# Transformer trunk: gated recurrence, grouped attention with compressed keys, pooling, gated merge

A Trainium2 kernel in raw Bass, and a series of changes to it. Each change is traced through the code, then its result is given.

The kernel streams weight slabs through `W`; the scalar engine makes the high part `WH`, the vector engine the low part `WL`, and the PE forms each product from three matmuls per chunk `k` into PSUM bank `s % 2`. Beside the slab of step `s`, the `mix(s)` of the scalar engine, the vector engine and the PE runs a piece of other work: a gated recurrence over eight heads from step `U0`, compressed-key attention from `CK`, sixteen attention heads from `H0`, and a pooling branch. The recurrence builds per-level factors in `QK`, scores in banks 2 to 5, masked scores in `PM` and values in bank 6. Many buffers are views of `R` and are reused by later stages. Counting semaphores order everything, and per-engine chains (`link`) order dependent instructions on one engine.

## The inputs

The reference program's inputs, by name, type and shape:

~~~text
x: float32 [1, 256, 1024]
pre_norm: float32 [1, 1024]
w_in: float32 [1, 1024, 12848]
cmp_pe_k: float32 [1, 32, 64]
cmp_pe_v: float32 [1, 32, 64]
cmp_w_k: float32 [1, 32, 64, 64]
cmp_w_v: float32 [1, 32, 64, 64]
pool_w: float32 [1, 4, 256, 256]
pool_scale: float32 [1, 1024]
hgrn_lb_logits: float32 [1, 1024]
hgrn_norm: float32 [1, 1024]
w_branch: float32 [1, 3, 1024, 1024]
w_out: float32 [1, 1024, 1024]
post_norm: float32 [1, 1024]
~~~

## The kernel

This version passes the check below. Parts that the changes do not touch are left out, as marked.

~~~python
from contextlib import ExitStack
import concourse.bass as bass
from concourse import mybir
F32 = mybir.dt.float32
F32R = mybir.dt.float32r
BF16 = mybir.dt.bfloat16
ALU = mybir.AluOpType
ACT = mybir.ActivationFunctionType
AX_X = mybir.AxisListType.X
P = 128
D = 1024
T = 256
KC = D // P
TT = T // P
SLAB = 256
HEADS, HEAD, GROUPS = 16, 64, 4
HPG = HEADS // GROUPS
CB, CS = 32, 16
NCMP = (T - CB) // CS + 1
SCALE = HEAD ** -0.5
HG = 8
EPS = 1e-6
WINDOWS = (2, 4, 8, 16)
LEVELS = (128, 64, 32, 16, 8, 4, 2, 1)
C_Q, C_KC, C_VC, C_KS, C_VS, C_KW, C_VW = 0, 1024, 1280, 1536, 1792, 2048, 2304
C_GATE, C_ASILU, C_BV, C_BSILU = 2560, 2608, 3632, 4656
C_HQ, C_HF, C_HI, C_CSILU, C_MERGE = 5680, 6704, 7728, 8752, 9776
GATES = 3 * HEADS
K_MASK, K_ID, K_ONE = 0, 448, 576
K_CAUSAL, K_CMASK, K_VALID, K_COUNT = 704, 832, 862, 864
K_ROWS = 928
K_ALL = 932
V_PRE, V_LB, V_HN, V_PS, V_PEK, V_PEV = 0, 8, 16, 24, 32, 64
V_ALL = 96
# ... lines 35 to 49 left out
SLABS = plan_slabs()
NS = len(SLABS)
WHERE = {(s[0], s[1]) + tuple(s[4:]): i for i, s in enumerate(SLABS)}
TOKEN_MAJOR = ("hv", "vs", "vw", "gate", "out")
BY_ACT = ("f", "bv", "silu", "merge", "out")
BY_DVE = ("hq", "hv", "kc", "vc", "ks", "kw", "vs", "vw", "gate", "q", "silu", "branch", "out")
ACT_READS = [sum(x[0] in BY_ACT for x in SLABS[:i + 1]) for i in range(NS)]
DVE_READS = [sum(x[0] in BY_DVE for x in SLABS[:i + 1]) for i in range(NS)]
U0 = 9
CK, CV, SC, TURN = 27, 28, 29, 31
H0 = 30
G0 = 33
NU = HG * TT
def trunk(nc, x, small, consts, w_in, cmp_w, pool_w, w_branch, w_out, post_norm, out):
    ctx = ExitStack()
    with ctx:
        def sb(name, shape, dt=F32):
            return ctx.enter_context(nc.sbuf_tensor(name, shape, dt))
        def sem(name):
            return ctx.enter_context(nc.semaphore(name))
        ps = ctx.enter_context(nc.psum_tensor("ps", [P, 8, 512], F32))
        ps_flat = ps[:].rearrange("p a b -> p (a b)")
        W = sb("W", [P, 3, KC, SLAB])
        WH = sb("WH", [P, 3, KC, SLAB], F32R)
        WL = sb("WL", [P, 2, KC, SLAB], F32R)
# ... lines 75 to 78 left out
        R = sb("R", [P, 8, 2048])
        OC = sb("OC", [P, HG, T])
        PM = sb("PM", [P, 2, 704])
        CP = sb("CP", [P, 2048])
        KD = sb("KD", [P, 2, GROUPS, T])
        VV = sb("VV", [P, 2, TT, SLAB])
        CVD = sb("CVD", [P, 4, GROUPS * HEAD])
        CKD = sb("CKD", [P, GROUPS, 16])
        TG = sb("TG", [P, 2, 512])
        K = sb("K", [P, K_ALL])
        V = sb("V", [P, V_ALL])
        IB = sb("IB", [P, P], BF16)
        MB = sb("MB", [P, P], BF16)
        GT = sb("GT", [P, TT, GATES])
        st = sb("st", [P, 176])
        HK = R[:, 0, :].rearrange("p (h t) -> p h t", h=HG)
        HA = R[:, 1, :].rearrange("p (h t) -> p h t", h=HG)
        HQ = R[:, 2, :].rearrange("p (h t) -> p h t", h=HG)
        HV = R[:, 3, :].rearrange("p (i n) -> p i n", i=TT)
        QK = [R[:, 4 + 2 * b:6 + 2 * b, :].rearrange("p a (l h t) -> p (a l) h t", h=2, t=T) for b in range(2)]
# ... lines 99 to 101 left out
        BV = HA
        PP = R[:, 2, 0:1536].rearrange("p (a n) -> p a n", a=2)
        M = R[:, 3, :].rearrange("p (c t) -> p c t", c=KC)
        WC = [R[:, 4 + 2 * b:6 + 2 * b, :].rearrange("p a (k n) -> p (a k) n", n=P) for b in range(2)]
        OA = R[:, 4, :].rearrange("p (c t) -> p c t", c=KC)
        PW = R[:, 5, :].rearrange("p (g k n) -> p g k n", g=4, k=2)
        MX = R[:, 6, :].rearrange("p (c t) -> p c t", c=KC)
        WA = R[:, 7, 0:512].rearrange("p (c t) -> p c t", c=2)
        WB = R[:, 7, 512:1024].rearrange("p (c t) -> p c t", c=2)
        BR = R[:, 7, 1024:2048].rearrange("p (a n) -> p a n", a=2)
        BR2 = R[:, 3, 0:1024].rearrange("p (a n) -> p a n", a=2)
        XR = R[:, 0, :].rearrange("p (i n) -> p i n", i=TT)
        POST = R[:, 1, 0:D]
        Y = R[:, 4, :].rearrange("p (i n) -> p i n", i=TT)
        OUT = R[:, 6, :].rearrange("p (i n) -> p i n", i=TT)
        SQ = TG[:, 0, 0:T]
        LR = TG[:, 0, T:2 * T]
        RS = TG[:, 1, 0:T]
        PTS = PM[:].rearrange("p a b -> p (a b)")[:, 0:768]
        U = PM[:].rearrange("p a b -> p (a b)")[:, 768:1280]
        cpe = CP[:, 0:1920].rearrange("p (v k g c) -> p v k g c", v=2, k=CB, g=2)
        cvT = R[:, 7, 0:256].rearrange("p (g i c) -> p g i c", g=2, i=4)
        SM = CP[:, 1024:1504].rearrange("p (i h c) -> p i h c", i=TT, h=HEADS)
        PC = CP[:, 0:1024].rearrange("p (i h c) -> p i h c", i=TT, h=HEADS)
        PCT = CP[:, 1024:2048].rearrange("p (g t) -> p g t", g=GROUPS)
# ... lines 127 to 167 left out
        def slab_source(s):
            kind, n, w, col = SLABS[s][:4]
            src = {"in": w_in[0], "out": w_out[0]}.get(w)
            if src is None:
                src = w_branch[0, w]
            width = GATES if kind == "gate" else SLAB
            return src[:, col:col + width].rearrange("(k p) n -> p k n", p=P), width
        def width(s):
            return GATES if SLABS[s][0] == "gate" else SLAB
        def bank(s):
            return ps[:, s % 2, :]
        def head(h):
            return h // 2, h % 2, h // HPG
        block = ctx.enter_context(nc.Block())
        @block.sync
        def _(sp):
            def load_slab(s):
                if s >= 3:
                    sp.wait_ge(s_lo, s - 2)
                src, n = slab_source(s)
                sp.dma_start(W[:, s % 3, :, 0:n], src).then_inc(s_land[s % 3], 16)
# ... lines 189 to 193 left out
            for s in range(NS):
# ... lines 195 to 212 left out
                if s == NS - 8:
                    sp.wait_ge(s_as, HEADS)
                    sp.wait_ge(s_pool, 4)
                    sp.dma_start(XR, x[0].rearrange("(i p) n -> p i n", p=P)).then_inc(s_xr, 16)
                    sp.dma_start(POST, post_norm.to_broadcast((P, D))).then_inc(s_post, 16)
# ... lines 218 to 222 left out
        def _(pool):
            chain = [0]
            def link(ins):
                chain[0] += 1
                ins.then_inc(s_pc, 1)
                pool.wait_ge(s_pc, chain[0])
            for p in range(4):
                pool.wait_ge(s_scan, p + 1)
                if p >= 2:
                    pool.wait_ge(s_hp, 4 * (p - 1))
                else:
                    pool.wait_ge(s_xn, 2)
                    pool.wait_ge(s_xt, 4)
                a2 = HA[:, 2 * p:2 * p + 2, :].rearrange("p h t -> p (h t)")
                for i, b in enumerate(LEVELS):
                    n = 2 * T // (2 * b)
                    av = a2.rearrange("p (n w) -> p n w", w=2 * b)
                    dv = QK[p % 2][:, i].rearrange("p h t -> p (h t)").rearrange("p (n w) -> p n w", w=2 * b)
                    edge = av[:, :, b - 1:b].to_broadcast((P, n, b))
                    last = pool.tensor_tensor(dv[:, :, 0:b], edge, av[:, :, 0:b], ALU.subtract)
                    if i:
                        last = pool.tensor_tensor(dv[:, :, b:2 * b], av[:, :, b:2 * b], edge, ALU.subtract)
                last.then_inc(s_sub, 1)
            for a in range(2):
                pool.wait_ge(s_hp, 12 + 4 * a)
                pool.wait_ge(s_sub, 4)
                if a:
                    pool.wait_ge(s_zero, 2)
                pool.memset(WC[a][0:64, :, 64:128], 0.0).then_inc(s_zero, 1)
                pool.wait_ge(s_zero, 2 * a + 1)
                pool.memset(WC[a][64:128, :, 0:64], 0.0).then_inc(s_zero, 1)
            pool.wait_ge(s_zero, 4)
            pool.wait_ge(s_cpe, 3)
            def pool_group(g):
                w = WINDOWS[g]
                src = BV[:, 2 * g:2 * g + 2, :]
                if g == 0:
                    pool.wait_ge(s_read_a, ACT_READS[WHERE[("bv", 3)]])
                else:
                    pool.wait_ge(s_pool, g)
                cur, sh, flip = src, 1, 0
                while sh < w:
                    dst = (WA, WB)[flip]
                    link(pool.tensor_tensor(dst[:, :, sh:T], cur[:, :, sh:T], cur[:, :, 0:T - sh], ALU.add))
                    link(pool.tensor_copy(dst[:, :, 0:sh], cur[:, :, 0:sh]))
                    cur, sh, flip = dst, sh * 2, 1 - flip
                dst = (WA, WB)[flip]
                link(pool.tensor_scalar(dst, cur, 1.0 / w, None, ALU.mult))
                cnt = K[:, K_COUNT + 16 * g:K_COUNT + 16 * g + w].rearrange("p (a n) -> p a n", a=1)
                link(pool.tensor_tensor(dst[:, :, 0:w], cur[:, :, 0:w], cnt.to_broadcast((P, 2, w)), ALU.mult))
                pool.tensor_tensor(src, dst, src, ALU.subtract).then_inc(s_pool, 1)
            def scale_head(h):
                pool.wait_ge(s_aw, h + 1)
                w = st_w[:, h % 2]
                pp = PP[:, h % 2]
                for j in range(2):
                    pool.tensor_scalar(pp[:, 256 * j:256 * j + 256], pp[:, 256 * j:256 * j + 256],
                                       w[:, j:j + 1], None, ALU.mult)
                for j in range(2):
                    last = pool.tensor_scalar(pp[:, 512 + 128 * j:640 + 128 * j], pp[:, 512 + 128 * j:640 + 128 * j],
                                              w[:, 2 + j:3 + j], None, ALU.mult)
                last.then_inc(s_scl, 1)
            def add_merged(b, n):
                k = 4 * (2 - b) + n
                pool.wait_ge(s_read_v, DVE_READS[WHERE[("branch", n, b)]])
                m = M[:, 2 * n:2 * n + 2, :].rearrange("p c t -> p (c t)")
                if b < 2:
                    pool.wait_ge(s_madd, k - 3)
                    pool.tensor_tensor(m, m, U, ALU.add).then_inc(s_madd, 1)
                else:
                    pool.tensor_copy(m, U).then_inc(s_madd, 1)
            for s in range(H0, NS):
                if H0 <= s < H0 + HEADS:
# ... lines 296 to 301 left out
        def _(act):
            chain = [0]
            def link(ins):
                chain[0] += 1
                ins.then_inc(s_ac, 1)
                act.wait_ge(s_ac, chain[0])
            def hi(s):
                act.wait_ge(s_land[s % 3], 16 * (s // 3 + 1))
                if s >= 3:
                    act.wait_ge(s_prod, s - 2)
                n = width(s)
                act.activation(WH[:, s % 3, :, 0:n], W[:, s % 3, :, 0:n], ACT.Copy).then_inc(s_hi, 1)
            def mix(s):
                if s == U0 - 5:
                    for p in range(4):
                        act.wait_ge(s_fk, p + 1)
                        f = OC[:, 2 * p:2 * p + 2, :]
                        act.activation(f, f, ACT.Ln).then_inc(s_ln, 1)
                for p in range(4):
                    if s == U0 - 3 + 4 * p:
                        act.wait_ge(s_sub, p + 1)
                        act.wait_ge(s_scan, p + 1)
                        q = QK[p % 2]
                        act.activation(q[:, 0, :, P:T], HA[:, 2 * p:2 * p + 2, P:T], ACT.Exp)
                        act.activation(q[:, 0, :, 0:P], q[:, 0, :, 0:P], ACT.Exp)
                        act.activation(q[:, 1:8].rearrange("p l h t -> p (l h t)"),
                                       q[:, 1:8].rearrange("p l h t -> p (l h t)"), ACT.Exp).then_inc(s_hexp, 1)
                for h in range(HG):
                    if s == U0 + 2 + 2 * h:
                        act.wait_ge(s_hoc, h + 1)
                        act.activation(SQ, OC[:, h, :], ACT.Square).then_inc(s_hsq, 1)
                    if s == U0 + 3 + 2 * h:
                        act.wait_ge(s_hss, h + 1)
                        if h:
                            act.wait_ge(s_hn, h)
                        link(act.activation(LR, ps[:, 7, 0:T], ACT.Ln, scale=1.0 / P, bias=st_eps))
                        act.activation(RS, LR, ACT.Exp, scale=-0.5).then_inc(s_hrs, 1)
                if s == CK:
                    act.wait_ge(s_read_v, DVE_READS[WHERE[("gate", 0)]])
                    act.activation(GT[:], GT[:], ACT.Tanh, scale=0.5).then_inc(s_gt, 1)
                if s == CV:
                    act.wait_ge(s_ck, 1)
                    kd = CKD[:].rearrange("p (c g) n -> p c g n", g=2)
                    act.dma_start(kd[64:128, :, 0, 0:NCMP], kd[0:64, :, 0, 0:NCMP]).then_inc(s_dup[2], 16)
                    act.dma_start(kd[0:64, :, 1, 0:NCMP], kd[64:128, :, 1, 0:NCMP]).then_inc(s_dup[2], 16)
                if s == SC:
                    act.wait_ge(s_csm, 1)
                    sm = SM.rearrange("p i h c -> p (i h c)")
                    act.activation(sm, sm, ACT.Exp).then_inc(s_cexp, 1)
                if s == TURN:
                    act.wait_ge(s_cpe, 5)
                    act.activation(PCT[:, 0:2].rearrange("p g t -> p (g t)"), ps[:, 6, :],
                                   ACT.Copy).then_inc(s_pct_a, 1)
                h = s - H0
                if 0 <= h < HEADS:
                    act.wait_ge(s_nb, h + 1)
                    if h >= 2:
                        act.wait_ge(s_at, h - 1)
                    pp, nb, sm = PP[:, h % 2], st_nb[:, h % 2], st_sum[:, h % 2]
                    for j in range(2):
                        act.activation(pp[:, 256 * j:256 * j + 256], ps[:, 2, 256 * j:256 * j + 256], ACT.Exp,
                                       bias=nb[:, j:j + 1], scale=SCALE, accum_out=sm[:, j:j + 1])
                    for j in range(2):
                        last = act.activation(pp[:, 512 + 128 * j:640 + 128 * j], ps[:, 3, 128 * j:128 * j + 128],
                                              ACT.Exp, bias=nb[:, 2 + j:3 + j], scale=SCALE,
# ... lines 367 to 378 left out
                if s >= 1 and SLABS[s - 1][0] == "silu":
# ... lines 380 to 382 left out
                    if b < 2:
                        act.wait_ge(s_prod, WHERE[("branch", 3, b + 1)] + 1)
                    act.activation(bH[:, 2 * n:2 * n + 2, :].rearrange("p c t -> p (c t)"), (BR2 if k < 4 else BR)[:, k % 2, :],
                                   ACT.Copy).then_inc(s_bhi, 1)
                if SLABS[s][0] == "out":
                    for n in ((0, 1, 2, 3) if SLABS[s][1] == 0 else ()):
                        merged_hi(n)
            def merged_hi(n):
                act.wait_ge(s_madd, 9 + n)
                act.wait_ge(s_prod, WHERE[("merge", 3, 0)] + 1)
                act.activation(hH[:, 2 * n:2 * n + 2, :].rearrange("p c t -> p (c t)"),
                               M[:, 2 * n:2 * n + 2, :].rearrange("p c t -> p (c t)"),
                               ACT.Copy, scale=0.5).then_inc(s_mhi, 1)
            def read(s):
# ... lines 397 to 407 left out
                elif kind in ("silu", "merge"):
                    if s == WHERE[("silu", 0, 2)]:
                        act.wait_ge(s_hn, HG)
                    if s >= WHERE[("silu", 2, 2)]:
                        act.wait_ge(s_read_v, DVE_READS[s - 1] - (0 if SLABS[s - 1][0] == "branch" else 1))
                    act.activation(TG[:, tslot(s), :], bank(s), ACT.Tanh, scale=0.5).then_inc(s_read_a, 1)
                else:
# ... lines 415 to 443 left out
        def _(dve):
            chain = [0]
            def link(ins):
                chain[0] += 1
                ins.then_inc(s_dc, 1)
                dve.wait_ge(s_dc, chain[0])
            def lo(s):
                dve.wait_ge(s_hi, s + 1)
                if s >= 2:
                    dve.wait_ge(s_prod, s - 1)
                n = width(s)
                dve.tensor_tensor(WL[:, s % 2, :, 0:n], W[:, s % 3, :, 0:n], WH[:, s % 3, :, 0:n],
                                  ALU.subtract).then_inc(s_lo, 1)
            def forget(p):
                dve.wait_ge(s_read_a, ACT_READS[WHERE[("f", p)]])
                for h in range(2 * p, 2 * p + 2):
                    last = dve.tensor_scalar(OC[:, h, :], OC[:, h, :], st_lb[:, 4, h:h + 1], st_lb[:, 3, h:h + 1],
                                             ALU.mult, ALU.add)
                link(last)
                link(dve.tensor_scalar(HK[:, 2 * p:2 * p + 2, :], OC[:, 2 * p:2 * p + 2, :], -1.0, 1.0,
                                       ALU.mult, ALU.add))
                dve.tensor_scalar(OC[:, 2 * p:2 * p + 2, :], OC[:, 2 * p:2 * p + 2, :], 1e-18, None,
                                  ALU.max).then_inc(s_fk, 1)
            def mix(s):
                if 1 <= s <= 4:
                    forget(s - 1)
                if s in (4, 5, 6, 7):
                    p = s - 4
                    dve.wait_ge(s_ln, p + 1)
                    for h in range(2 * p, 2 * p + 2):
                        for i in range(TT):
                            last = dve.tensor_tensor_scan(HA[:, h, i * P:(i + 1) * P], ones,
                                                          OC[:, h, i * P:(i + 1) * P], 0.0, ALU.mult, ALU.add)
                    last.then_inc(s_scan, 1)
                u = s - U0
                if 0 <= u < NU:
                    dve.wait_ge(s_hp, u + 1)
                    if u >= 2:
                        dve.wait_ge(s_hpv, u - 1)
                    b0 = 2 + 2 * (u % 2)
                    n = 576 if u % 2 == 0 else 704
                    dve.tensor_tensor(PM[:, u % 2, 0:n], ps_flat[:, 512 * b0:512 * b0 + n], K[:, 0:n],
                                      ALU.mult).then_inc(s_hmask, 1)
                for h in range(HG):
                    if s == U0 + 2 + 2 * h:
                        dve.wait_ge(s_hpv, 2 * h + 2)
                        dve.tensor_copy(OC[:, h, :], ps[:, 6, 0:T]).then_inc(s_hoc, 1)
                    if s == U0 + 3 + 2 * h:
                        dve.wait_ge(s_hrs, h + 1)
                        dve.scalar_tensor_tensor(out=OC[:, h, :], in0=OC[:, h, :], scalar=st_hn[:, h:h + 1], in1=RS,
                                                 op0=ALU.mult, op1=ALU.mult).then_inc(s_hn, 1)
                for p in range(4):
                    if s in (U0 - 2 + 4 * p, U0 - 1 + 4 * p):
                        part = s - (U0 - 2 + 4 * p)
                        dve.wait_ge(s_hexp, p + 1)
                        kk = HK[:, 2 * p:2 * p + 2, :].rearrange("p h t -> p (h t)")
                        qq = HQ[:, 2 * p:2 * p + 2, :].rearrange("p h t -> p (h t)")
                        for i in range(4 * part, 4 * part + 4):
                            b = LEVELS[i]
                            ev = QK[p % 2][:, i].rearrange("p h t -> p (h t)").rearrange("p (n w) -> p n w", w=2 * b)
                            kv = kk.rearrange("p (n w) -> p n w", w=2 * b)
                            qv = qq.rearrange("p (n w) -> p n w", w=2 * b)
                            dve.tensor_tensor(ev[:, :, 0:b], ev[:, :, 0:b], kv[:, :, 0:b], ALU.mult)
                            last = dve.tensor_tensor(ev[:, :, b:2 * b], ev[:, :, b:2 * b], qv[:, :, b:2 * b], ALU.mult)
                        link(last)
                        if part:
                            last = dve.tensor_tensor(qq, qq, kk, ALU.mult)
                            last.then_inc(s_hmul, 1)
                if s == CK:
                    dve.wait_ge(s_cpe, 1)
                    ckd = CKD[:].rearrange("p (c g) n -> p c g n", g=2)
                    pk = ps[:, 7, 0:30].rearrange("p (g c) -> p g c", g=2)
                    dve.tensor_copy(ckd[0:64, :, 0, 0:15], pk[0:64])
                    dve.tensor_copy(ckd[64:128, :, 1, 0:15], pk[64:128]).then_inc(s_ck, 1)
                if s == CV:
                    dve.wait_ge(s_cpe, 2)
                    pv = ps[:, 7, 0:30].rearrange("p (g c) -> p g c", g=2)
                    link(dve.memset(R[:, 7, 0:256], 0.0))
                    for g in range(2):
                        last = dve.tensor_copy(cvT[:, g, :, 0:15],
                                               pv[:, g:g + 1, :].to_broadcast((P, 4, NCMP)))
                    last.then_inc(s_cv, 1)
                    link(dve.memset(PC.rearrange("p i h c -> p (i h c)"), 0.0))
                    dve.wait_ge(s_gt, 1)
                    dve.tensor_scalar(GT[:], GT[:], 1.0, 0.5, ALU.add, ALU.mult).then_inc(s_gg, 1)
                if s == SC:
                    dve.wait_ge(s_cpe, 4)
                    for i, hh in ((i, hh) for i in range(TT) for hh in range(2)):
# ... lines 532 to 534 left out
                        last = dve.scalar_tensor_tensor(out=sm, in0=sc[:, :, 0:NCMP], scalar=SCALE,
                                                        in1=cm.to_broadcast((P, HEADS // 2, NCMP)),
                                                        op0=ALU.mult, op1=ALU.add)
                    link(last)
                    smf = SM.rearrange("p i h c -> p (i h) c")
                    link(dve.tensor_reduce(st_mx, smf, AX_X, ALU.max))
                    mxv = st_mx.rearrange("p (h c) -> p h c", c=1)
                    dve.tensor_tensor(smf, smf, mxv.to_broadcast((P, 32, NCMP)), ALU.subtract).then_inc(s_csm, 1)
# ... lines 543 to 546 left out
                if s == SC + 1:
                    dve.wait_ge(s_cexp, 1)
                    dve.wait_ge(s_gg, 1)
                    smf = SM.rearrange("p i h c -> p (i h) c")
                    link(dve.tensor_reduce(st_cs, smf, AX_X, ALU.add))
                    link(dve.tensor_scalar(st_cs, st_cs, 1e-30, None, ALU.max))
                    link(dve.reciprocal(st_cs, st_cs))
                    for i in range(TT):
# ... lines 555 to 563 left out
                if s == TURN:
                    dve.wait_ge(s_cpe, 5)
                    dve.tensor_copy(PCT[:, 2:4].rearrange("p g t -> p (g t)"), ps[:, 7, :]).then_inc(s_pct, 1)
                h = s - H0
                if 0 <= h < HEADS:
# ... lines 569 to 580 left out
                if 0 <= g < 4:
                    dve.wait_ge(s_pmix, g + 1)
                    for c in range(2):
                        last = dve.tensor_scalar(MX[:, 2 * g + c, :], ps[:, 7, 256 * c:256 * c + 256],
# ... lines 585 to 601 left out
            def late(s):
                h = s - H0
                if 0 <= h < HEADS:
                    dve.wait_ge(s_exp, h + 1)
                    if h >= 2:
                        dve.wait_ge(s_scl, h - 1)
                    w = st_w[:, h % 2]
                    link(dve.tensor_scalar(w, st_sum[:, h % 2], 1e-30, None, ALU.max))
                    link(dve.reciprocal(w, w))
                    dve.tensor_tensor(w[:, 0:2], w[:, 0:2], GT[:, 1, 3 * h + 1:3 * h + 3], ALU.mult)
                    dve.tensor_tensor(w[:, 2:4], w[:, 2:4], GT[:, 0, 3 * h + 1:3 * h + 3], ALU.mult)\
                        .then_inc(s_aw, 1)
            def read(s):
# ... lines 615 to 618 left out
                if kind in ("silu", "branch", "out"):
                    dve.wait_ge(s_read_a, ACT_READS[s if kind != "branch" else s - 1])
                b = bank(s)
                b2 = b.rearrange("p (c t) -> p c t", c=2)
# ... lines 623 to 646 left out
                elif kind == "silu":
# ... lines 648 to 655 left out
                    if br == 0:
                        dve.wait_ge(s_aoa, HG)
                    if br == 1:
                        dve.wait_ge(s_px, 4)
                    if k >= 2:
                        dve.wait_ge(s_bhi, k - 1)
                    dve.tensor_tensor((BR2 if k < 4 else BR)[:, k % 2, :], src, U, ALU.mult).then_inc(s_br, 1)
                    return
                elif kind == "branch":
# ... lines 665 to 709 left out
            dve.wait_ge(s_hx, 3 + KC + 1)
            link(dve.reciprocal(st_r, st_q))
            dve.wait_ge(s_read_v, DVE_READS[NS - 1])
            dve.wait_ge(s_xr, 16)
# ... lines 714 to 717 left out
        def _(pe):
            def product(s):
                kind, n = SLABS[s][:2]
                pe.wait_ge(s_lo, s + 1)
                if s >= 2:
                    if SLABS[s - 2][0] in BY_ACT:
                        pe.wait_ge(s_read_a, ACT_READS[s - 2])
                    if SLABS[s - 2][0] in BY_DVE:
                        pe.wait_ge(s_read_v, DVE_READS[s - 2])
                ah, al = (bH, bL) if kind == "branch" else (hH, hL)
                wh, wl = WH[:, s % 3], WL[:, s % 2]
                w = width(s)
                for c in range(2):
                    for k in range(KC):
# ... lines 732 to 736 left out
                            pe.wait_ge(s_mlo, k // 2 + 1)
                        if kind in TOKEN_MAJOR:
                            o = bank(s)[:, w * c:w * c + w]
                            pairs = [(a[:, k, P * c:P * c + P], b[:, k, 0:w])
                                     for a, b in ((ah, wl), (al, wh), (ah, wh))]
                        else:
                            o = bank(s)[:, T * c:T * c + T]
                            pairs = [(b[:, k, P * c:P * c + P], a[:, k, :])
                                     for a, b in ((ah, wl), (al, wh), (ah, wh))]
                        for j, (l, r) in enumerate(pairs):
                            mm = pe.matmul(o, l, r, start=(k == 0 and j == 0), stop=(k == KC - 1 and j == 2))
                mm.then_inc(s_prod, 1)
            def hg_scores(u):
                h, i = u // 2, u % 2
                p, hp = h // 2, h % 2
                if u % 4 == 0:
                    pe.wait_ge(s_hmul, p + 1)
                if u >= 2:
                    pe.wait_ge(s_hmask, u - 1)
                b0 = 2 + 2 * (u % 2)
                o = ps_flat[:, 512 * b0:512 * b0 + 1024]
                q = QK[p % 2]
                for lv in range(1, 8):
                    b = LEVELS[lv]
                    t = q[:, lv, hp, P * i:P * i + P]
                    up = t.rearrange("p (n w) -> p n w", w=2 * b)[:, :, b:2 * b]
                    pe.matmul(o[:, 64 * (lv - 1):64 * lv], t, up, start=(lv == 1), stop=False)
                for half in range(2):
                    mm = pe.matmul(o[:, 448 + 64 * half:512 + 64 * half], ones,
                                   HQ[:, h, P * i + 64 * half:P * i + 64 * half + 64], start=(half == 1),
                                   stop=(half == 0 or i == 0))
                if i:
                    mm = pe.matmul(o[:, 576:704], q[:, 0, hp, 0:P], q[:, 0, hp, P:T], start=False, stop=True)
                mm.then_inc(s_hp, 1)
            def hg_values(u):
                h, i = u // 2, u % 2
                pe.wait_ge(s_hmask, u + 1)
                pe.wait_ge(s_read_v, DVE_READS[WHERE[("hv", h // 2)]])
                if h and i == 0:
                    pe.wait_ge(s_hoc, h)
                o = ps[:, 6, P * i:P * i + P]
                v = HV[:, i, P * h:P * h + P]
                pm = PM[:, u % 2]
                mm = pe.matmul(o, v, pm[:, 448:576], start=True, stop=False)
                if i:
                    mm = pe.matmul(o, HV[:, 0, P * h:P * h + P], pm[:, 576:704], start=False, stop=False)
                for lv in range(1, 8):
                    b = LEVELS[lv]
                    ov = o.rearrange("p (n w) -> p n w", w=2 * b)[:, :, b:2 * b]
                    mm = pe.matmul(ov, v, pm[:, 64 * (lv - 1):64 * lv], start=False, stop=(lv == 7))
                mm.then_inc(s_hpv, 1)
            def compress(a):
                pe.wait_ge(s_cw[a], 32)
                pe.wait_ge(s_zero, 2 * a + 2)
                if a:
                    pe.wait_ge(s_ck, 1)
                else:
                    pe.wait_ge(s_hn, HG)
                for k in range(CB):
                    mm = pe.matmul(ps[:, 7, 0:30], WC[a][:, k, :], cpe[:, a, k].rearrange("p g c -> p (g c)"),
                                   start=(k == 0), stop=(k == CB - 1))
                mm.then_inc(s_cpe, 1)
            def mix(s):
                if 0 <= s - U0 < NU:
                    hg_scores(s - U0)
                if 0 <= s - U0 - 1 < NU:
                    hg_values(s - U0 - 1)
                for h in range(HG):
                    if s == U0 + 3 + 2 * h:
                        pe.wait_ge(s_hsq, h + 1)
                        if h:
                            pe.wait_ge(s_hrs, h)
                        pe.matmul(ps[:, 7, 0:T], ones, SQ, start=True, stop=True).then_inc(s_hss, 1)
                if s in (CK, CV):
                    compress(s - CK)
                if s == SC:
                    pe.wait_ge(s_cv, 1)
                    for g in range(2):
                        mm = pe.transpose(ps[:, 6, 128 * g:128 * g + 128], cvT[:, g].rearrange("p i c -> p (i c)"), ident)
                    mm.then_inc(s_cpe, 1)
                    pe.wait_ge(s_dup[2], 32)
                    pe.wait_ge(s_read_v, DVE_READS[WHERE[("q", 3)]])
                    for i in range(TT):
                        for h in range(HEADS):
                            m, hh, g = head(h)
                            r = slice(64 * hh, 64 * hh + 64)
                            at = 128 * i + 16 * m
                            mm = pe.matmul(ps[:, 7 - 2 * hh, at:at + NCMP], qT[r, m, P * i:P * i + P],
                                           CKD[r, g, 0:NCMP], start=(i == 0 and m == 0),
                                           stop=(i == TT - 1 and m == HEADS // 2 - 1))
                    mm.then_inc(s_cpe, 1)
                if s == TURN:
                    pe.wait_ge(s_cpc, 1)
                    pe.wait_ge(s_cvd, 1)
                    for g in range(GROUPS):
                        for i in range(TT):
                            mm = pe.transpose(ps[:, 6 + g // 2, 256 * (g % 2) + P * i:256 * (g % 2) + P * i + P],
                                              PC[:, i, 4 * g:4 * g + 4, :].rearrange("p h c -> p (h c)"), ident)
                    mm.then_inc(s_cpe, 1)
                if 0 <= s - H0 < HEADS:
                    at_scores(s - H0)
# ... lines 838 to 842 left out
                if 0 <= g < 4:
                    pe.wait_ge(s_pool, g + 1)
                    pe.wait_ge(s_pw, 64)
                    if g == 0:
# ... lines 847 to 849 left out
                    for c in range(2):
                        for k in range(2):
                            mm = pe.matmul(ps[:, 7, 256 * c:256 * c + 256], PW[:, g, k, P * c:P * c + P],
                                           BV[:, 2 * g + k, :], start=(k == 0), stop=(k == 1))
                    mm.then_inc(s_pmix, 1)
            def at_scores(h):
                m, hh, g = head(h)
# ... lines 857 to 870 left out
                pe.matmul(ps[:, 3, 0:256].rearrange("p (a k) -> p a k", a=2), IB[:],
                          MB[:].rearrange("p (a k) -> p a k", a=1).to_broadcast((P, 2, P)),
                          start=False, stop=True).then_inc(s_as, 1)
            def at_turn(h):
                pe.wait_ge(s_scl, h + 1)
                if h:
                    pe.wait_ge(s_apt, h)
                    pe.wait_ge(s_apv2, h)
                pp = PP[:, h % 2]
                o = ps_flat[:, 512 * 4:512 * 4 + 768]
                for a in range(2):
                    pe.transpose(o[:, 384 * a:384 * a + 128], pp[:, 512 + 128 * a:640 + 128 * a], ident)
                    pe.transpose(o[:, 384 * a + 128:384 * a + 256], pp[:, 256 * a:256 * a + 128], ident)
                    mm = pe.transpose(o[:, 384 * a + 256:384 * a + 384], pp[:, 256 * a + 128:256 * a + 256], ident)
                mm.then_inc(s_at, 1)
            def at_values(h):
                m, hh, g = head(h)
# ... lines 888 to 897 left out
                for a in range(2):
                    pe.matmul(o, VV[:, a, 0, HEAD * g:HEAD * g + HEAD], PTS[:, 384 * a:384 * a + 256],
                              start=False, stop=False)
                    mm = pe.matmul(o[:, P:T], VV[:, a, 1, HEAD * g:HEAD * g + HEAD],
                                   PTS[:, 384 * a + 256:384 * a + 384], start=False, stop=(a == 1))
                mm.then_inc(s_apv, 1)
            pe.wait_ge(s_small, 32)
            for c in range(KC):
# ... lines 906 to 909 left out
                if c % 2:
                    mm.then_inc(s_xt, 1)
            for s in range(NS):
                mix(s)
                product(s)
def tslot(s):
    return s % 2
# ... lines 917 to 937 left out
def kernel(x, pre_norm, w_in, cmp_pe_k, cmp_pe_v, cmp_w_k, cmp_w_v, pool_w, pool_scale,
# ... lines 939 to 942 left out
    def by_partition(v):
        return np.asarray(v).reshape(KC, P).T
    def twice(pe):
        t = np.asarray(pe)[0].T
        return np.concatenate([t, t], axis=0)
# ... lines 948 to 958 left out
    args = [nc.dram_tensor(n, a.shape, mybir.dt.from_np(a.dtype), kind="ExternalInput").ap()
            for n, a in arrays.items()]
    out = nc.dram_tensor("out", (1, T, D), F32, kind="ExternalOutput").ap()
# ... lines 962 to 965 left out
~~~

## The check

Each version is built for the chip and then run in the instruction-level simulator with its race detector on. The run must end, and the outputs must be finite and agree with the reference within bounds. A version can fail by a data race (a PSUM bank conflict among them), a semaphore race, a deadlock, NaN or inf, wrong values, a read of memory that it has not written, or a refusal by the build. The simulator fills memory that was never written with NaN and refuses most reads of bytes that still belong to an earlier tile.

## Change 1, to the kernel above

~~~diff
--- before.py
+++ after.py
@@ -749,8 +749,8 @@
             def hg_scores(u):
                 h, i = u // 2, u % 2
                 p, hp = h // 2, h % 2
-                if u % 4 == 0:
-                    pe.wait_ge(s_hmul, p + 1)
+                if i == 0:
+                    pe.wait_ge(s_hmul, h + 1)
                 if u >= 2:
                     pe.wait_ge(s_hmask, u - 1)
                 b0 = 2 + 2 * (u % 2)
~~~

In `hg_scores` the PE now waits at the first half of every head for `s_hmul` to reach `h + 1`, where it waited once per pair for `p + 1`. Two things are to be checked: whether the increments of `s_hmul` in the vector engine's `mix` reach `h + 1` for every head, and whether each such increment can be issued without first needing the `s_hp` that the waiting `hg_scores` call produces.

One line raises `s_hmul`: `last.then_inc(s_hmul, 1)` under `if part:`, at step `U0 - 1 + 4 * p`. With `U0 = 9` those are steps 8, 12, 16 and 20, four increments in all. The new wait asks for 1 to 8, one value per head. Head 1 starts at `u = 2`, which is step 11, and asks for 2, while the second increment belongs to step 12.

Before the multiplies of step 12, the vector engine's `mix` executes `dve.wait_ge(s_hp, u + 1)`, asking for 3 at step 11 and 4 at step 12. `s_hp` rises once per `hg_scores` call, and only `u = 0` and `u = 1` have finished, so it stands at 2.

The circle is closed. The PE is held in `hg_scores(2)` with `s_hmul` at 1 and 2 wanted; the vector engine is held at step 11 with `s_hp` at 2 and 3 wanted. That heads 4 to 7 ask for more than four is a second fault, which head 1 forestalls. Neither engine can move again.

Verdict: it deadlocks.

Result: the version deadlocked.

~~~text
DeadlockException: Deadlock detected!
simulate(): machine quiescent with 18 timeline(s) still parked — deadlock:
  core 0 I-1265: parked on SemWait { wait: SyncWait { sync_type: semaphore, id: 116, ant_name: Some("hg_scores"), wait_mode: sem_ge_imm, wait_value: Some(3), wait_reg: None }, receive_overhead_ns: 11 }
  core 0 I-252: parked on SemWait { wait: SyncWait { sync_type: semaphore, id: 116, ant_name: Some("hg_scores"), wait_mode: sem_ge_imm, wait_value: Some(4), wait_reg: None }, receive_overhead_ns: 35 }
  core 0 I-253: parked on DeviceAcquire { device: Engine { engine: Pool, component: WAIT_STAGE }, role: OTHER, parts: DeviceParts { mask: 65535, mode: 0 } }
  core 0 I-254: parked on DeviceAcquire { device: Engine { engine: Pool, component: WAIT_STAGE }, role: OTHER, parts: DeviceParts { mask: 65535, mode: 0 } }
[cut]
~~~

## Change 2, to the kernel above

This one passes the check and is taken as given; a later change starts from it.

~~~diff
--- before.py
+++ after.py
@@ -258,8 +258,8 @@
                 src = BV[:, 2 * g:2 * g + 2, :]
                 if g == 0:
                     pool.wait_ge(s_read_a, ACT_READS[WHERE[("bv", 3)]])
-                else:
-                    pool.wait_ge(s_pool, g)
+                if g:
+                    pool.wait_ge(s_pmix, g)
                 cur, sh, flip = src, 1, 0
                 while sh < w:
                     dst = (WA, WB)[flip]
@@ -481,9 +481,17 @@
                     if u >= 2:
                         dve.wait_ge(s_hpv, u - 1)
                     b0 = 2 + 2 * (u % 2)
-                    n = 576 if u % 2 == 0 else 704
-                    dve.tensor_tensor(PM[:, u % 2, 0:n], ps_flat[:, 512 * b0:512 * b0 + n], K[:, 0:n],
-                                      ALU.mult).then_inc(s_hmask, 1)
+                    n = P * (1 + u % 2)
+                    link(dve.tensor_tensor(PM[:, u % 2, 0:n], ps[:, b0 + 1, 0:n], K[:, K_ID:K_ID + n], ALU.mult))
+                    for lv in range(1, 8):
+                        b = LEVELS[lv]
+                        to = PM[:, u % 2, 0:P].rearrange("p (n w) -> p n w", w=2 * b)[:, :, b:2 * b]
+                        c = slice(64 * (lv - 1), 64 * lv)
+                        last = dve.copy_predicated(to, K[:, c].bitcast(mybir.dt.uint32).rearrange(
+                            "p (n w) -> p n w", w=b), ps[:, b0, c].rearrange("p (n w) -> p n w", w=b))
+                        if lv < 7:
+                            link(last)
+                    last.then_inc(s_hmask, 1)
                 for h in range(HG):
                     if s == U0 + 2 + 2 * h:
                         dve.wait_ge(s_hpv, 2 * h + 2)
@@ -492,23 +500,17 @@
                         dve.wait_ge(s_hrs, h + 1)
                         dve.scalar_tensor_tensor(out=OC[:, h, :], in0=OC[:, h, :], scalar=st_hn[:, h:h + 1], in1=RS,
                                                  op0=ALU.mult, op1=ALU.mult).then_inc(s_hn, 1)
-                for p in range(4):
-                    if s in (U0 - 2 + 4 * p, U0 - 1 + 4 * p):
-                        part = s - (U0 - 2 + 4 * p)
-                        dve.wait_ge(s_hexp, p + 1)
-                        kk = HK[:, 2 * p:2 * p + 2, :].rearrange("p h t -> p (h t)")
-                        qq = HQ[:, 2 * p:2 * p + 2, :].rearrange("p h t -> p (h t)")
-                        for i in range(4 * part, 4 * part + 4):
-                            b = LEVELS[i]
-                            ev = QK[p % 2][:, i].rearrange("p h t -> p (h t)").rearrange("p (n w) -> p n w", w=2 * b)
-                            kv = kk.rearrange("p (n w) -> p n w", w=2 * b)
-                            qv = qq.rearrange("p (n w) -> p n w", w=2 * b)
+                for h in range(HG):
+                    if s == U0 - 2 + 2 * h:
+                        dve.wait_ge(s_hexp, h // 2 + 1)
+                        for i, b in enumerate(LEVELS):
+                            ev = QK[h // 2 % 2][:, i, h % 2].rearrange("p (n w) -> p n w", w=2 * b)
+                            kv = HK[:, h].rearrange("p (n w) -> p n w", w=2 * b)
+                            qv = HQ[:, h].rearrange("p (n w) -> p n w", w=2 * b)
                             dve.tensor_tensor(ev[:, :, 0:b], ev[:, :, 0:b], kv[:, :, 0:b], ALU.mult)
                             last = dve.tensor_tensor(ev[:, :, b:2 * b], ev[:, :, b:2 * b], qv[:, :, b:2 * b], ALU.mult)
                         link(last)
-                        if part:
-                            last = dve.tensor_tensor(qq, qq, kk, ALU.mult)
-                            last.then_inc(s_hmul, 1)
+                        dve.tensor_tensor(HQ[:, h], HQ[:, h], HK[:, h], ALU.mult).then_inc(s_hmul, 1)
                 if s == CK:
                     dve.wait_ge(s_cpe, 1)
                     ckd = CKD[:].rearrange("p (c g) n -> p c g n", g=2)
@@ -749,24 +751,20 @@
             def hg_scores(u):
                 h, i = u // 2, u % 2
                 p, hp = h // 2, h % 2
-                if u % 4 == 0:
-                    pe.wait_ge(s_hmul, p + 1)
+                if i == 0:
+                    pe.wait_ge(s_hmul, h + 1)
                 if u >= 2:
                     pe.wait_ge(s_hmask, u - 1)
                 b0 = 2 + 2 * (u % 2)
-                o = ps_flat[:, 512 * b0:512 * b0 + 1024]
                 q = QK[p % 2]
                 for lv in range(1, 8):
                     b = LEVELS[lv]
                     t = q[:, lv, hp, P * i:P * i + P]
                     up = t.rearrange("p (n w) -> p n w", w=2 * b)[:, :, b:2 * b]
-                    pe.matmul(o[:, 64 * (lv - 1):64 * lv], t, up, start=(lv == 1), stop=False)
-                for half in range(2):
-                    mm = pe.matmul(o[:, 448 + 64 * half:512 + 64 * half], ones,
-                                   HQ[:, h, P * i + 64 * half:P * i + 64 * half + 64], start=(half == 1),
-                                   stop=(half == 0 or i == 0))
+                    pe.matmul(ps[:, b0, 64 * (lv - 1):64 * lv], t, up, start=(lv == 1), stop=(lv == 7))
+                mm = pe.matmul(ps[:, b0 + 1, 0:P], ones, HQ[:, h, P * i:P * i + P], start=True, stop=(i == 0))
                 if i:
-                    mm = pe.matmul(o[:, 576:704], q[:, 0, hp, 0:P], q[:, 0, hp, P:T], start=False, stop=True)
+                    mm = pe.matmul(ps[:, b0 + 1, P:2 * P], q[:, 0, hp, 0:P], q[:, 0, hp, P:T], start=False, stop=True)
                 mm.then_inc(s_hp, 1)
             def hg_values(u):
                 h, i = u // 2, u % 2
@@ -777,13 +775,9 @@
                 o = ps[:, 6, P * i:P * i + P]
                 v = HV[:, i, P * h:P * h + P]
                 pm = PM[:, u % 2]
-                mm = pe.matmul(o, v, pm[:, 448:576], start=True, stop=False)
+                mm = pe.matmul(o, v, pm[:, 0:P], start=True, stop=(i == 0))
                 if i:
-                    mm = pe.matmul(o, HV[:, 0, P * h:P * h + P], pm[:, 576:704], start=False, stop=False)
-                for lv in range(1, 8):
-                    b = LEVELS[lv]
-                    ov = o.rearrange("p (n w) -> p n w", w=2 * b)[:, :, b:2 * b]
-                    mm = pe.matmul(ov, v, pm[:, 64 * (lv - 1):64 * lv], start=False, stop=(lv == 7))
+                    mm = pe.matmul(o, HV[:, 0, P * h:P * h + P], pm[:, P:2 * P], start=False, stop=True)
                 mm.then_inc(s_hpv, 1)
             def compress(a):
                 pe.wait_ge(s_cw[a], 32)
~~~

## Change 3, to the kernel above

~~~diff
--- before.py
+++ after.py
@@ -506,9 +506,7 @@
                             dve.tensor_tensor(ev[:, :, 0:b], ev[:, :, 0:b], kv[:, :, 0:b], ALU.mult)
                             last = dve.tensor_tensor(ev[:, :, b:2 * b], ev[:, :, b:2 * b], qv[:, :, b:2 * b], ALU.mult)
                         link(last)
-                        if part:
-                            last = dve.tensor_tensor(qq, qq, kk, ALU.mult)
-                            last.then_inc(s_hmul, 1)
+                        dve.tensor_tensor(HQ[:, h], HQ[:, h], HK[:, h], ALU.mult).then_inc(s_hmul, 1)
                 if s == CK:
                     dve.wait_ge(s_cpe, 1)
                     ckd = CKD[:].rearrange("p (c g) n -> p c g n", g=2)
~~~

The product of `HQ` and `HK` is now taken on `HQ[:, h]` in both parts of each pair's step, incrementing `s_hmul` each time, instead of on the whole pair in the second part. Two things are to be checked: whether `h` at that line names the head whose product is due, and whether `s_hmul` reaches `p + 1` only after all of that pair's `QK` and `HQ` products are written.

The `for h in range(HG)` loop that stands before this code in `mix` runs on every call and leaves `h` at 7. The enclosing loop binds `p`, not `h`. So all eight executions, at steps 7, 8, 11, 12, 15, 16, 19 and 20, name head 7; heads 0 to 6 never get their product.

At step 7 `HK[:, 7]` exists, since `forget(3)` ran at step 4. `HQ[:, 7]` lies in `R[:, 2, :]` and comes with the fourth `hq` slab: 1024 columns from `C_HQ` to `C_HF`, 256 a slab. The PE makes one product per step, so slabs 0 to 6 precede step 7. Four are `f` slabs, which `forget` needs by step 4, leaving three for four `hq` slabs. Pair 3's columns are otherwise first called for at step 19, so the line reads them unwritten.

`s_hmul` also rises after levels 0 to 3 alone, though `hg_scores(0)` reads levels 1 to 7. That call comes at step 9, after the bad read at step 7.

Verdict: it reads memory that it has not written, or goes out of bounds.

Result: the version read memory that it had not written, or went out of bounds.

~~~text
RuntimeError: Attempt to read data for sbuf tensor R (id: 13) accessed memory that's uninitialized
~~~

## Change 4, on top of change 2

~~~diff
--- before.py
+++ after.py
@@ -258,8 +258,8 @@
                 src = BV[:, 2 * g:2 * g + 2, :]
                 if g == 0:
                     pool.wait_ge(s_read_a, ACT_READS[WHERE[("bv", 3)]])
-                if g:
-                    pool.wait_ge(s_pmix, g)
+                else:
+                    pool.wait_ge(s_pool, g)
                 cur, sh, flip = src, 1, 0
                 while sh < w:
                     dst = (WA, WB)[flip]
~~~

In `pool_group`, groups after the first wait for `s_pool` to reach `g` instead of for `s_pmix` to reach `g`. Two things are to be checked: whether `s_pool` at `g` ensures that the previous group's last subtract has finished with `WA` and `WB` before they are rewritten, and whether no buffer that group `g` writes is still being read by the PE's matmuls for group `g - 1`.

`s_pool` is raised by `pool.tensor_tensor(src, dst, src, ALU.subtract).then_inc(s_pool, 1)`, the last instruction of each group. The groups before `g` contribute `g` increments. Inside a group every earlier write of `WA` and `WB` goes through `link`, which waits for its completion, so the subtract is the only one open at the end. The Trainium skill's GPSIMD Engine Reference says that consecutive Pool instructions are no barrier between the cores; a wait on the producer's semaphore is what counts, and `pool.wait_ge(s_pool, g)` is that wait.

For group `g - 1` the PE reads `PW[:, g - 1, k]` and `BV[:, 2 * g - 2 + k]`, with `k` 0 or 1. Group `g` writes `WA` and `WB` in `R[:, 7, 0:1024]`, and `BV[:, 2 * g:2 * g + 2]`. `BV` is in `R[:, 1]` and `PW` in `R[:, 5]`, so nothing overlaps.

The PE raises `s_pmix` to `g` only after `s_pool` reached `g`, so the new wait is met sooner than the one it replaces and can close no circle.

Verdict: it passes the check.

Result: the version passed the check.
